# A change to a kernel

A Trainium2 kernel in Tile. Each change is traced through the code before it is run; then its result is given, and at the end why.

## The inputs

From the reference program:

~~~python
D_MODEL = 1024
BATCH = 1
SEQ = 256
DEPTH = 2
N_MIXERS = 2
N_CONV_LAYERS = (DEPTH + 1) // 2
N_MLA_LAYERS = DEPTH // 2
N_DENSE_LAYERS = (DEPTH + 1) // 2
N_MOE_LAYERS = DEPTH // 2
CONV_WIDTH = 3
N_HEADS = 8
QK_NOPE_DIM = 128
QK_ROPE_DIM = 64
QK_HEAD_DIM = QK_NOPE_DIM + QK_ROPE_DIM
V_HEAD_DIM = 128
Q_LORA_RANK = 384
KV_LORA_RANK = 256
ROPE_THETA = 10000.0
Q_BLOCK = 128
D_FF_DENSE = 2816
N_EXPERTS = 8
TOP_K = 2
D_FF_EXPERT = 2048
EPS = 1e-6
DEPTH_2 = 1
HEAD_DIM = 64
A_Q_HEADS = 8
A_KV_HEADS = 2
A_GROUP = A_Q_HEADS // A_KV_HEADS
B_HEADS = 4
B_V_DIM = 2 * HEAD_DIM
A_Q = A_Q_HEADS * HEAD_DIM
A_KV = A_KV_HEADS * HEAD_DIM
B_QK = B_HEADS * 2 * HEAD_DIM
B_V = B_HEADS * B_V_DIM
MIX_WIDTH = A_Q + B_V
IN_WIDTH = A_Q + 2 * A_KV + 2 * B_QK + B_V
D_FF = 4 * D_MODEL
GRID_W = 64
REL_BUCKETS = 32
REL_MAX_DIST = 128
_drawn_inputs = setup_inputs
def setup_inputs(seed=0):
    out = dict(first_inputs(seed))
    for name, value in second_inputs(seed + 1).items():
        if name != "x":
            out[name + "_2"] = value
    return out
def setup_inputs(seed=0):
    import zlib
    import numpy as np
    out = dict(_drawn_inputs(seed))
    spreads = {}
    factors = {'mla_q_a_norm': 8.0,
     'mla_kv_a_norm': 5.695,
     'mla_q_norm': 8.0,
     'mla_k_norm': 7.214,
     'a_q_norm_g_2': 8.0,
     'a_k_norm_g_2': 8.0,
     'b_k_norm_g_2': 10.461,
     'lambda_q1_2': 8.717,
     'lambda_k2_2': 24.414,
     'b_q_norm_g_2': 2.696,
     'b_subln_g_2': 5.709,
     'mlp_norm_g_2': 2.717}
    for name, (base, spread) in spreads.items():
        noise = np.random.default_rng([zlib.crc32(name.encode()), seed]).standard_normal(out[name].shape)
        drawn = base * np.exp(spread * noise) if base else spread * noise
        out[name] = __import__('jax').numpy.asarray(drawn.astype(out[name].dtype))
    for name, factor in factors.items():
        out[name] = (out[name] * factor).astype(out[name].dtype)
    return out
~~~

## The kernel

This version passes the check below. Parts that the changes do not touch are left out, as marked.

~~~python
import math
from contextlib import ExitStack, contextmanager
import numpy as np
import concourse.bass as bass
import concourse.tile as tile
from concourse import mybir
from concourse._compat import with_exitstack
F32 = mybir.dt.float32
F32R = mybir.dt.float32r
BF16 = mybir.dt.bfloat16
I32 = mybir.dt.int32
AF = mybir.ActivationFunctionType
OP = mybir.AluOpType
AX = mybir.AxisListType
P = 128
T = 256
D = 1024
KD = D // P
EPS = 1e-6
NEG = float(np.finfo(np.float32).min)
H, NOPE, ROPE, QK, DV = 8, 128, 64, 192, 128
QL, KL = 384, 256
FF = 2816
E, FE = 8, 2048
FF2 = 4096
LAMBDA_INIT = 0.8 - 0.6 * math.exp(-0.3 * 0)
RAW_BUFS = 7
UNIT_BUFS = 5
AHEAD = 1
MORE_BUFS = 3
IN_ORDER = (512, 0, 768, 1280, 256, 1024, 1536, 1792, 2048)
OUT_AT = (10, 12, 13)
OUT_ORDER = (0, 512, 256, 768)
@with_exitstack
def block_kernel(ctx: ExitStack, tc: tile.TileContext, i, out):
    nc = tc.nc
    const = ctx.enter_context(tc.tile_pool(name="const", bufs=1))
    small = ctx.enter_context(tc.tile_pool(name="small", bufs=2))
    raws = ctx.enter_context(tc.tile_pool(name="raws", bufs=RAW_BUFS))
    units = ctx.enter_context(tc.tile_pool(name="units", bufs=UNIT_BUFS))
    acts = ctx.enter_context(tc.tile_pool(name="acts", bufs=2))
    hts = ctx.enter_context(tc.tile_pool(name="hts", bufs=1))
    psum = ctx.enter_context(tc.tile_pool(name="psum", bufs=8, space=bass.MemoryType.PSUM))
    dram = ctx.enter_context(tc.tile_pool(name="dram", bufs=1, space=bass.MemoryType.DRAM))
    def bank(name="bank"):
        return psum.tile([P, 512], F32, tag="b", name=name)
    def mm(o, lhsT, rhs, start, stop):
        return nc.tensor.matmul(o, lhsT, rhs, start=start, stop=stop)
    def blocks(n, width=P):
        return [slice(k * width, (k + 1) * width) for k in range(n)]
    x = const.tile([P, 2, D], F32, name="x")
    for ns in blocks(2, 512):
        nc.sync.dma_start(x[:, 0, ns], i["x"][0, :P, ns])
    def row_bcast(pool, src, n, name, queue=nc.scalar, **kw):
        t = pool.tile([P, n], F32, name=name, **kw)
        queue.dma_start(t, bass.AP(tensor=src.tensor, offset=src.offset, ap=[[0, P], [1, n]]))
        return t
    gain_rows = iter([i["norm_mix"][0], i["norm_ffn"][0], i["norm_mix"][1], i["norm_ffn"][1],
                      i["attn_norm_g_2"][0], i["mlp_norm_g_2"][0]])
    def next_gain(queue=nc.scalar):
        src = next(gain_rows, None)
        return None if src is None else row_bcast(acts, src, D, "gain", queue, bufs=1)
    gain = []
    first_gain = next(gain_rows)
    for ns in blocks(2, 512):
        nc.sync.dma_start(x[:, 1, ns], i["x"][0, P:, ns])
    @contextmanager
    def behind(*instructions):
        with ExitStack() as stack:
            for ins in instructions:
                stack.enter_context(tc.issue_after(ins.ins))
            yield
    fence, halves = [], []
    more, turn = [], [0]
    def load(src, a, b):
        pool = raws
        if more:
            pool = more[0] if turn[0] % (RAW_BUFS + MORE_BUFS) >= RAW_BUFS else raws
            turn[0] += 1
        t = pool.tile([P, 2048], F32, tag="raw", name="raw")
        v = t[:, : a * b].rearrange("p (a b) -> p a b", a=a)
        nc.sync.dma_start(v, src.rearrange("(a p) b -> p a b", p=P))
        return v
    def split(v):
        a, b = v.shape[1], v.shape[2]
        hi = units.tile([P, 1024], F32R, tag="hi", name="w_hi")
        lo = units.tile([P, 1024], F32R, tag="lo", name="w_lo")
        hv = hi[:, : a * b].rearrange("p (a b) -> p a b", a=a)
        lv = lo[:, : a * b].rearrange("p (a b) -> p a b", a=a)
        with behind(*fence):
            halves[:] = [nc.scalar.copy(hv, v),
                         nc.vector.tensor_tensor(lv, v, hv.bitcast(F32), op=OP.subtract)]
        return hv, lv
    def rows_of(w, order=None):
        for c in order or range(0, w.shape[0], 256):
            v = load(w[c : c + 256, :], 2, D)
            for k in range(2):
                yield split(v[:, k : k + 1])
    def columns_of(w):
        for c in range(0, w.shape[1], 256):
            v = load(w[:, c : c + 256], KD, 256)
            for fs in blocks(2):
                yield split(v[:, :, fs])
    def chunks(n):
        wide = n // 512
        cuts = [512] * (wide - 1) + [n % 512] * (n % 512 > 0) + [512]
        return [slice(sum(cuts[:k]), sum(cuts[: k + 1])) for k in range(len(cuts))]
    def chunk_of(w, cs):
        width = cs.stop - cs.start
        for rs in blocks(width // 256, D * 256 // width):
            v = load(w[rs, cs], 2048 // width, width)
            for k in blocks(2, 1024 // width):
                yield split(v[:, k])
    def up_and_down(ups, w_down, part=chunk_of):
        lower = rows_of(w_down)
        behind = 0
        for cs in chunks(w_down.shape[0]):
            for u in ups:
                yield from part(u, cs)
            for _ in range(behind):
                yield next(lower)
            behind = (cs.stop - cs.start) // P
        yield from lower
# ... lines 124 to 126 left out
        for _ in range(0, KD, 2):
# ... lines 128 to 169 left out
    def get():
        while len(ready) <= AHEAD:
            ready.append(next(stream, None))
        return ready.pop(0)
    def prepare(n):
        while len(ready) < n:
            ready.append(next(stream))
    def hilo(hi, lo, src, scale=None):
        if scale is None:
            nc.scalar.copy(hi, src)
            nc.vector.tensor_tensor(lo, src, hi.bitcast(F32), op=OP.subtract)
        else:
            nc.scalar.activation(hi, src, AF.Copy, scale=scale)
            nc.vector.scalar_tensor_tensor(lo, src, scale, hi.bitcast(F32), op0=OP.mult, op1=OP.subtract)
    def mm3(o, a_hi, a_lo, w_hi, w_lo, start, stop):
        mm(o, a_hi, w_hi, start, False)
        mm(o, a_lo, w_hi, False, False)
        mm(o, a_hi, w_lo, False, stop)
    def proj_T(h, fresh=False):
        o = bank().rearrange("p (f t) -> p f t", f=2)
        for f in range(2):
            hi, lo = get()
            late, early = ((hi, h[1]), (lo, h[0])) if fresh and f == 0 else ((lo, h[0]), (hi, h[1]))
            for k in range(KD):
                mm(o[:, f], hi[:, k], h[0][:, k], k == 0, False)
            for k in range(KD):
                mm(o[:, f], early[0][:, k], early[1][:, k], False, False)
            for k in range(KD):
                mm(o[:, f], late[0][:, k], late[1][:, k], False, k == KD - 1)
        return o
    def proj(h, width, fresh=None, midway=None):
        n = 1024 // width
        banks = [bank()[:, :width] for _ in range(2)]
# ... lines 203 to 211 left out
        for k0 in range(0, KD, n):
# ... lines 213 to 220 left out
    def new_acc():
        return [[bank("acc") for _ in range(2)] for _ in range(2)]
    def down(acc, parts, first=False, last=0, done=None, midway=None):
        def one(t, n, a, k, w, start, stop):
            ts, ns = slice(t * P, (t + 1) * P), slice(n * 512, (n + 1) * 512)
            mm3(acc[t][n], a[0][:, k, ts], a[1][:, k, ts], w[0][:, 0, ns], w[1][:, 0, ns], start, stop)
# ... lines 227 to 242 left out
    ident = const.tile([P, P], F32, name="ident")
# ... lines 244 to 246 left out
    mhalf = const.tile([P, 32], F32, name="mhalf")
    nc.vector.memset(mhalf, -0.5)
    warm = const.tile([P, 1], F32, name="warm")
    nc.scalar.activation(warm, mhalf[:, 0:1], AF.Square)
    cols = const.tile([P, 64], F32, name="cols")
    col_of = {}
    def turn_rows(rows, r, n):
        b = bank()
        nc.tensor.transpose(b[:, :n], rows, ident[:n, :n])
        nc.vector.tensor_copy(cols[:, r : r + n], b[:, :n])
    def columns(pool):
        rows = pool.tile([5, P], F32, name="rows")
        r = 0
        for name, src, n in (
            ("gq", i["mla_q_norm"][0][0:NOPE], 1), ("gk", i["mla_k_norm"][0][0:NOPE], 1),
            ("sub", i["b_subln_g_2"][0], 1), ("bq", i["b_q_norm_g_2"][0], 1), ("bk", i["b_k_norm_g_2"][0], 1),
        ):
# ... lines 264 to 275 left out
    def col(name):
        r0, n = col_of[name]
        return cols[:, r0 : r0 + n]
    def power(ms, m):
        rs = small.tile([P, 32], F32, name="rs")
        nc.gpsimd.tensor_tensor(rs[:, :m], ms, mhalf[:, :m], op=OP.pow)
        return rs[:, :m]
    def h_pair(name="hT"):
        t = hts.tile([P, KD, 2, T], F32R, tag="hT", name=name)
        return t[:, :, 0], t[:, :, 1]
    def first_norm(g):
        hi, lo = h_pair()
        xn = acts.tile([P, 2, D], F32, tag="xn", name="xn", bufs=1)
        factors = []
        for t in range(2):
            ss = small.tile([P, 2], F32, name="ss")
            for n, ns in enumerate(blocks(2, 512)):
                nc.scalar.activation(xn[:, t, ns], x[:, t, ns], AF.Square, accum_out=ss[:, n : n + 1])
            ms = small.tile([P, 1], F32, name="ms")
# ... lines 295 to 298 left out
        for t, ts in enumerate(blocks(2)):
# ... lines 300 to 312 left out
        return hi, lo
    def turned_in(hi, lo, src, k0, n):
        v = bank()[:, : n * P].rearrange("p (k t) -> p k t", k=n)
        for k, ks in enumerate(blocks(n)):
            nc.tensor.transpose(v[:, k], src[:, ks], ident)
        copy = nc.scalar.copy(hi[:, k0 : k0 + n], v)
        return lambda: (copy, nc.vector.tensor_tensor(lo[:, k0 : k0 + n], v, hi[:, k0 : k0 + n].bitcast(F32),
                                                      op=OP.subtract))
    class Entry:
        def __init__(self):
            self.both = hts.tile([P, KD, 2, T], F32R, tag="hT", name="hT")
            self.h = self.both[:, :, 0], self.both[:, :, 1]
            self.xg = acts.tile([P, 2, D], F32, tag="xn", name="xg", bufs=1)
            self.ss, self.ms, self.rs = (small.tile([P, 2], F32, name=n) for n in ("ss", "ms2", "rs2"))
        def half(self, t, acc=None):
            if t:
                self.second = acc
            else:
                self.enter(0, acc)
        def finish(self):
            self.enter(1, self.second)
            gain[0] = next_gain()
        def enter(self, t, acc):
            g, ts = gain[0], blocks(2)[t]
            left = []
            for n, ns in enumerate(blocks(2, 512)):
                if acc is not None:
                    nc.vector.tensor_tensor(x[:, t, ns], x[:, t, ns], acc[n], op=OP.add)
                nc.vector.tensor_tensor(self.xg[:, t, ns], x[:, t, ns], g[:, ns], op=OP.mult)
                left.append(turned_in(*(v[:, :, ts] for v in self.h), self.xg[:, t, ns], 4 * n, 4))
            for rest in left:
                fence[:] = rest()
            junk = acts.tile([P, D], BF16, tag="sg", name="junk")
            nc.scalar.activation(junk, x[:, t], AF.Square, accum_out=self.ss[:, t : t + 1])
            ms = self.ms[:, t : t + 1]
            nc.vector.tensor_scalar(ms, self.ss[:, t : t + 1], 1.0 / D, EPS, op0=OP.mult, op1=OP.add)
            nc.gpsimd.tensor_tensor(self.rs[:, t : t + 1], ms, mhalf[:, :1], op=OP.pow)
    mla_const = ExitStack()
    latent = mla_const.enter_context(tc.tile_pool(name="latent", bufs=1))
    mla_tab = latent.tile([P, 2, 4, 64], F32, name="mla_tab")
    axial_tab = const.tile([P, 2, 4, 64], F32, name="axial_tab")
    causal = latent.tile([P, 384], F32, name="causal")
    low_gain = latent.tile([P, QL + KL], F32, name="low_gain")
    lam = const.tile([P, 2], F32, name="lam")
    nlam = const.tile([P, 1], F32, name="nlam")
    wide_d = dram.tile([P, 4, 512], F32, name="wide_d")
    def mla_tables(pool):
        invf = row_bcast(pool, i["c_invf"], 32, "invf")
        posi = pool.tile([P, 2], I32, name="posi")
# ... lines 362 to 369 left out
        posf = pool.tile([P, 2], F32, name="posf")
        nc.vector.tensor_copy(posf, posi)
        angles = pool.tile([P, 2, 2, 32], F32, name="angles")
# ... lines 373 to 375 left out
        turns = pool.tile([P, 2, 32], F32, name="turns")
        whole = pool.tile([P, 2, 32], I32, name="whole")
# ... lines 378 to 385 left out
        over = pool.tile([P, 2, 32], F32, name="over")
# ... lines 387 to 395 left out
        sines = pool.tile([P, 2, 2, 32], F32, name="sines")
        nc.scalar.activation(sines, angles, AF.Sin)
        sin, cos = sines[:, 0], sines[:, 1]
        nsin = pool.tile([P, 2, 32], F32, name="nsin")
# ... lines 400 to 409 left out
    def axial_tables(pool):
        axcs = pool.tile([P, 2, 2, 64], F32, name="axcs")
# ... lines 412 to 423 left out
    def bias_rows(pool):
        rb = pool.tile([32, 4], F32, name="rb")
        nc.scalar.dma_start(rb, i["rel_bias_2"])
        onehot = pool.tile([32, 512], F32, name="onehot")
        nc.scalar.dma_start(onehot, i["c_bucket"])
        yield
        wide = pool.tile([4, 512], F32, name="wide")
        b = bank()
        mm(b[:4], rb, onehot, True, True)
        nc.vector.tensor_copy(wide, b[:4])
        nc.scalar.dma_start(wide_d.rearrange("p h c -> h p c"), wide[:, None, :].to_broadcast([4, P, 512]))
    def lambda_sums(pool):
        lams = [row_bcast(pool, i[f"lambda_{n}_2"][0], 64, f"lam_{n}") for n in ("q1", "k1", "q2", "k2")]
        yield
        lj = pool.tile([P, 64], F32, name="lj")
        for s in range(2):
            nc.vector.scalar_tensor_tensor(lj, lams[2 * s], 1.0, lams[2 * s + 1], op0=OP.mult, op1=OP.mult,
                                           accum_out=lam[:, s : s + 1])
    def negated_lambda():
        nc.scalar.activation(lam, lam, AF.Exp)
        nc.vector.tensor_tensor(nlam, lam[:, 1:2], lam[:, 0:1], op=OP.subtract)
        nc.vector.tensor_scalar(nlam, nlam, -LAMBDA_INIT, None, op0=OP.add)
    wr_hi, wr_lo = (const.tile([P, KD, E], F32R, name=f"wr_{s}") for s in ("hi", "lo"))
    def router_parts(pool):
        wr = pool.tile([P, KD, E], F32, name="wr")
        nc.scalar.dma_start(wr, i["moe_router"][0].rearrange("(k p) e -> p k e", p=P))
        yield
        hilo(wr_hi, wr_lo, wr)
    with tc.tile_pool(name="conv", bufs=2) as cp:
        row = cp.tile([1, D], F32, name="row", bufs=1)
        nc.scalar.dma_start(row, bass.AP(tensor=first_gain.tensor, offset=first_gain.offset, ap=[[D, 1], [1, D]]))
        rows = cp.tile([24, P], F32, name="rows", bufs=1)
        nc.scalar.dma_start(rows, i["conv_w"][0].rearrange("k (r p) -> (k r) p", p=P))
        one = cp.tile([1, P], F32, name="one", bufs=1)
        nc.vector.memset(one, 1.0)
        g = [bank() for _ in range(2)]
        for b, ns in zip(g, blocks(2, 512)):
# ... lines 461 to 464 left out
        y = [cp.tile([P, KD, T], F32R, name=f"y_{s}", bufs=1) for s in ("hi", "lo")]
        for f0 in range(0, KD, 2):
            pc = proj_T(h, f0 == 0)
            c_sb = cp.tile([P, 2, T], F32, name="c_sb")
# ... lines 469 to 473 left out
            v = cp.tile([P, 2, T + 2], F32, name="v")
            nc.vector.memset(v[:, :, 0:2], 0.0)
            nc.vector.tensor_tensor(v[:, :, 2:], c_sb, pu, op=OP.mult)
            cv = cp.tile([P, 2, T], F32, name="cv")
# ... lines 478 to 484 left out
            yv = cp.tile([P, 2, T], F32, name="yv")
# ... lines 486 to 488 left out
        entry = Entry()
        down(acc, [(y, k) for k in range(KD)], True, 4, entry.half)
    def ffn(n_ff, make, done):
        acc, waiting, turn = None, [], None
        sizes = [cs.stop - cs.start for cs in chunks(n_ff)]
        parts = lambda made, size: [(made, k) for k in range(size // P)]
        for n, size in enumerate(sizes):
            first_turn = turn
            turn = make(size, n == 0, (lambda: waiting.append(first_turn())) if n == 1 else None)
            if n:
                acc = acc or new_acc()
                down(acc, parts(waiting.pop(0), sizes[n - 1]), n == 1, midway=lambda: waiting.append(turn()))
        down(acc, parts(waiting.pop(0), size), False, 4, done)
    def new_parts(pool, shape):
        return [pool.tile(shape, F32R, name=f"a_{s}") for s in ("hi", "lo")]
    def token_major(pool, made, width):
        n = width // P
        a = [v[:, :n] for v in new_parts(pool, [P, 4, T])]
        for t, ts in enumerate(blocks(2)):
            turned_in(a[0][:, :, ts], a[1][:, :, ts], made[t], 0, n)()
        return a
    h, rs = entry.h, entry.rs
    with tc.tile_pool(name="parts0", bufs=2) as parts, tc.tile_pool(name="tables", bufs=1) as tp:
# ... lines 512 to 514 left out
        def gated(width, first, midway):
            pg = proj(h, width, entry.finish if first else None, midway)
            sg = [acts.tile([P, 512], F32, tag="sg", name="sg")[:, :width] for _ in range(2)]
# ... lines 518 to 528 left out
        def leave(t, acc):
            if t == 0:
                later.append(Entry())
            later[0].half(t, acc)
        ffn(FF, gated, leave)
    entry = later[0]
    h, ms, rs = entry.h, entry.ms, entry.rs
    with tc.tile_pool(name="mla", bufs=1) as mp, tc.tile_pool(name="heads", bufs=2) as hp:
        acc = new_acc()
        cut = ((0, QL), (QL, KL + ROPE))
        for k0 in range(0, KD, 4):
# ... lines 540 to 548 left out
        room = acts.tile([P, 2, D], F32, tag="xn", name="room", bufs=1)
        kr, junk = (room[:, :, c : c + ROPE] for c in (640, 704))
        low = [mp.tile([P, 5, T], F32R, name=f"low_{s}") for s in ("hi", "lo")]
        cqT, ckvT = ([v[:, c] for v in low] for c in (slice(0, 3), slice(3, 5)))
        for t, ts in enumerate(blocks(2)):
# ... lines 554 to 559 left out
        ss = mp.tile([P, 4], F32, name="ss4")
        low_ms = mp.tile([P, 2, 2], F32, name="low_ms")
        low_junk = acts.tile([P, D], BF16, tag="sg", name="junk")
# ... lines 563 to 565 left out
        eps_ms = mp.tile([P, 2], F32, name="eps_ms")
# ... lines 567 to 570 left out
        rkv = mp.tile([P, 2], F32, name="rkv")
        nc.gpsimd.tensor_tensor(rkv, low_ms[:, 1], mhalf[:, :2], op=OP.pow)
        krs = mp.tile([P, 2], F32, name="krs")
        nc.vector.tensor_tensor(krs, low_ms[:, 1], rkv, op=OP.mult)
        nc.vector.tensor_tensor(krs, krs, rs, op=OP.mult)
        ssr = mp.tile([P, 2], F32, name="ssr")
# ... lines 577 to 581 left out
        nc.vector.tensor_scalar(low_ms[:, 0], low_ms[:, 0], QK * EPS, None, op0=OP.mult)
        def rotate(dst, src, tab, n, tmp):
            a, b = (v[:, None, :].to_broadcast([P, n, 64]) for v in tab)
            nc.vector.tensor_tensor(tmp, src, a, op=OP.mult)
            nc.vector.tensor_tensor(dst[:, :, 0:32], src[:, :, 32:64], b[:, :, 0:32], op=OP.mult)
            nc.vector.tensor_tensor(dst[:, :, 32:64], src[:, :, 0:32], b[:, :, 32:64], op=OP.mult)
            nc.gpsimd.tensor_tensor(dst, dst, tmp, op=OP.add)
        kr1 = mla_tab[:, :, 2:3]
        krt = mp.tile([P, 1, ROPE], F32, name="krt")
        for t in range(2):
            rotate(kr1[:, t], kr[:, t, None, :], (mla_tab[:, t, 2], mla_tab[:, t, 3]), 1, krt)
        oT = [mp.tile([P, H, T], F32R, name=f"o_{s}") for s in ("hi", "lo")]
        def two_heads(p):
# ... lines 595 to 604 left out
            ss = hp.tile([P, 2, 2, 2], F32, name="ss8")
            q_sb = hp.tile([P, 2, 384], F32, name="q_sb")
# ... lines 607 to 618 left out
            r8 = hp.tile([P, 2, 2, 2], F32, name="r8")
# ... lines 620 to 622 left out
            v_sb = acts.tile([P, 512], F32, tag="sg", name="v_sb").rearrange("p (t h d) -> p t h d", t=2, h=2)
# ... lines 624 to 634 left out
            qT = hp.tile([P, 3, T], F32, name="qT")
            kT = hp.tile([P, 3, T], F32, name="kT")
# ... lines 637 to 655 left out
            for hh, b in enumerate(banks):
                s = hp.tile([P, 384], F32, name="s", bufs=4)
                mx = hp.tile([P, 2], F32, name="mx", bufs=4)
                sm = hp.tile([P, 2], F32, name="sm", bufs=4)
# ... lines 660 to 667 left out
            for s, sm in probs:
                late[1] = nc.vector.reciprocal(sm, sm)
                share = hp.tile([P, 2, P], F32, name="share", bufs=4)
# ... lines 671 to 674 left out
            for (s, sm), share in zip(probs, shares):
# ... lines 676 to 678 left out
                pT = hp.tile([P, 384], F32, name="pT", bufs=4)
# ... lines 680 to 687 left out
        def advance(tasks):
            for task in list(tasks):
                if next(task, tasks) is tasks:
                    tasks.remove(task)
        acc = None
# ... lines 693 to 695 left out
        while step < H // 2 or tasks:
            if step < H // 2:
                tasks.append(two_heads(step))
            if step == H // 2 + 4:
                negated_lambda()
                acc = new_acc()
                fence[:] = late
                down(acc, [(oT, k) for k in range(4)], True)
            advance(tasks)
            step += 1
        entry = Entry()
        down(acc, [(oT, k) for k in range(4, 8)], False, 4, entry.half)
    mla_const.close()
    with ExitStack() as moe:
        room_y = moe.enter_context(tc.tile_pool(name="raws2", bufs=MORE_BUFS))
        more.append(room_y)
        ep = moe.enter_context(tc.tile_pool(name="moe", bufs=1))
        slots = ep.tile([P, T], F32, name="slots")
        nc.gpsimd.iota(slots, pattern=[[1, T]], base=-4096, channel_multiplier=0, allow_small_or_imprecise_dtypes=True)
        pos = ep.tile([P, 2, E], F32, name="pos")
        gate = ep.tile([P, 2, E, 2], F32, name="gate")
        most_i = ep.tile([P, 1], I32, name="most_i")
        h_hi, h_lo = (ep.tile([P, 2, D], F32R, name=f"h_{s}") for s in ("hi", "lo"))
        NC = FE // 512
        with tc.tile_pool(name="route", bufs=1) as rp:
            ones = rp.tile([P, P], BF16, name="ones")
            nc.gpsimd.memset(ones, 1.0)
            before = rp.tile([P, P], BF16, name="before")
            nc.gpsimd.affine_select(before, ones, pattern=[[1, P]], base=0, channel_multiplier=-1,
                                    compare_op=OP.is_gt, fill=0.0)
            least = rp.tile([P, 2, E, E], F32, name="least")
            nc.gpsimd.memset(least, 0.0)
            nc.gpsimd.affine_select(least, least, pattern=[[0, 2], [1, E], [-1, E]], base=0, channel_multiplier=0,
                                    compare_op=OP.is_gt, fill=float(np.finfo(np.float32).tiny))
            h, xn, rs = entry.h, entry.xg, entry.rs
            pl = bank()[:, : 2 * E].rearrange("p (t e) -> p t e", t=2)
            halved = []
            for t, ts in enumerate(blocks(2)):
                if t:
                    entry.finish()
                for j, (s, w) in enumerate(((0, wr_hi), (0, wr_lo), (1, wr_hi))):
                    for k in range(KD):
                        mm(pl[:, t], h[s][:, k, ts], w[:, k], j + k == 0, j == 2 and k == KD - 1)
                halved = [nc.scalar.copy(h_hi[:, t], xn[:, t])]
                nc.gpsimd.tensor_tensor(h_lo[:, t], xn[:, t], h_hi[:, t].bitcast(F32), op=OP.subtract)
            lg = rp.tile([P, 2, E], F32, name="lg")
            nc.vector.tensor_copy(lg, pl)
            me = lg[:, :, :, None].to_broadcast([P, 2, E, E])
            other = lg[:, :, None, :].to_broadcast([P, 2, E, E])
            ahead = rp.tile([P, 2, E, E], F32, name="ahead")
            nc.vector.tensor_tensor(ahead, other, me, op=OP.subtract)
            nc.vector.tensor_tensor(ahead, ahead, least, op=OP.is_ge)
            rank = rp.tile([P, 2, E], F32, name="rank")
            nc.vector.tensor_reduce(rank, ahead, axis=AX.X, op=OP.add)
            selb = rp.tile([P, 2, E], BF16, name="selb")
            nc.vector.tensor_scalar(selb, rank, 2.0, None, op0=OP.is_lt)
            pp = bank()[:, : 3 * E].rearrange("p (t e) -> p t e", t=3)
            mm(pp[:, 2], ones, selb[:, 0], True, False)
            mm(pp[:, 2], ones, selb[:, 1], False, True)
            mm(pp[:, 0], before, selb[:, 0], True, True)
            mm(pp[:, 1], ones, selb[:, 0], True, False)
            mm(pp[:, 1], before, selb[:, 1], False, True)
            most = rp.tile([P, 1], F32, name="most")
            nc.vector.tensor_reduce(most, pp[:, 2], axis=AX.X, op=OP.max)
            nc.vector.tensor_copy(most_i, most)
            nc.vector.scalar_tensor_tensor(pos, selb, -4096.0, pp[:, 0:2], op0=OP.mult, op1=OP.add)
            def gates(name):
                mx = rp.tile([P, 2], F32, name=f"mx_{name}")
                nc.vector.tensor_reduce(mx, lg, axis=AX.X, op=OP.max, negate=True)
                nc.vector.tensor_tensor(mx, mx, rs, op=OP.mult)
                sm = rp.tile([P, 2, 2], F32, name=f"sm_{name}")
                eg = rp.tile([P, 2, E], F32, name=f"eg_{name}")
                for t in range(2):
                    nc.scalar.activation(eg[:, t], lg[:, t], AF.Exp, bias=mx[:, t : t + 1], scale=rs[:, t : t + 1],
                                         accum_out=sm[:, 0, t : t + 1])
                nc.vector.reciprocal(sm[:, 0], sm[:, 0])
                for t in range(2):
                    nc.vector.scalar_tensor_tensor(eg[:, t], eg[:, t], sm[:, 0, t : t + 1], selb[:, t],
                                                   op0=OP.mult, op1=OP.mult)
                nc.vector.tensor_reduce(sm[:, 1], eg, axis=AX.X, op=OP.add)
                nc.vector.reciprocal(sm[:, 1], sm[:, 1])
                for t in range(2):
                    nc.vector.tensor_scalar(gate[:, t, :, 0], eg[:, t], sm[:, 1, t : t + 1], None, op0=OP.mult)
                    nc.vector.tensor_copy(gate[:, t, :, 1], rs[:, t : t + 1].to_broadcast([P, E]))
            chosen = [None]
            def choice(e0):
                pick = ep.tile([P, 2, 2, P], F32R, name="pick", bufs=2)
                for t in range(2):
                    chosen[0] = nc.vector.tensor_tensor(pick[:, t], slots[:, None, :P].to_broadcast([P, 2, P]),
                                                        pos[:, t, e0 : e0 + 2, None].to_broadcast([P, 2, P]),
                                                        op=OP.is_equal)
                return pick
            def the_rest():
# ... lines 789 to 791 left out
                with tc.If(n_most > P, label="rest"):
                    gates("rest")
                    with tc.For_i(0, E * NC) as g:
                        e, c = g // NC, g % NC
                        pick2 = ep.tile([P, 2, P], F32, tag="pick", name="pick2", bufs=2)
                        put2 = ep.tile([P, T], F32, tag="put", name="put2", bufs=2)
                        g2 = ep.tile([P, 2], F32, tag="gslot", name="g2", bufs=2)
                        room = hts.tile([P, 4, D], F32, tag="hT", name="room")
                        x2, y2 = room[:, 0].rearrange("p (k s) -> p k s", k=KD), room[:, 1]
                        a2, sg = room[:, 2, :512].rearrange("p (f s) -> p f s", f=4), room[:, 3, 512:]
                        def streamed(src, k):
                            w = (room[:, 2, 512:], room[:, 3, :512])[k % 2]
                            nc.gpsimd.dma_start(w, src)
                            return w
                        for t in range(2):
# ... lines 807 to 809 left out
                        for t, ts in enumerate(blocks(2)):
                            nc.tensor.transpose(b[:, ts], pick2[:, t], ident)
                        nc.vector.tensor_copy(put2, b[:, :T])
                        ge = ep.tile([P, 2, 1, 2], F32, tag="ge", name="ge", bufs=1)
                        nc.vector.tensor_copy(ge, gate[:, :, bass.ds(e, 1)])
# ... lines 815 to 817 left out
                        nc.vector.tensor_copy(g2, b[:, 0:2])
                        for k0 in range(0, KD, 4):
                            v = bank().rearrange("p (k s) -> p k s", k=4)
                            for k in range(4):
                                ks = slice((k0 + k) * P, (k0 + k + 1) * P)
                                for t in range(2):
                                    mm(v[:, k], xn[:, t, ks], pick2[:, t], t == 0, t == 1)
                            nc.vector.tensor_copy(x2[:, k0 : k0 + 4], v)
                        both = []
                        for w_all in (wg_all, wu_all):
                            b = bank()
                            for k, ks in enumerate(blocks(KD)):
                                w = streamed(w_all[bass.ds(e, 1), ks, bass.ds(c * 512, 512)]
                                             .rearrange("e p f -> p (e f)"), k)
                                mm(b, x2[:, k], w, k == 0, k == KD - 1)
                            both.append(b)
                        nc.scalar.activation(sg, both[0], AF.Silu, scale=g2[:, 1:2])
                        nc.vector.scalar_tensor_tensor(sg, both[1], g2[:, 1:2], sg, op0=OP.mult, op1=OP.mult)
# ... lines 836 to 838 left out
                        nc.vector.tensor_copy(a2, bt.rearrange("p (f s) -> p f s", f=4))
                        yb = [bank("yb") for _ in range(2)]
                        for f in range(4):
                            for n, ns in enumerate(blocks(2, 512)):
                                w = streamed(wd_all[bass.ds(g * 512 + f * P, P), ns], n)
                                mm(yb[n], a2[:, f], w, f == 0, f == 3)
                        for n, ns in enumerate(blocks(2, 512)):
                            nc.vector.tensor_scalar(y2[:, ns], yb[n], g2[:, 0:1], None, op0=OP.mult)
                        for t, ts in enumerate(blocks(2)):
                            for ns in blocks(2, 512):
                                b = bank()
                                mm(b, put2[:, ts], y2[:, ns], True, True)
                                nc.vector.tensor_tensor(x[:, t, ns], x[:, t, ns], b, op=OP.add)
            tc.mark_branch_hint_location("rest")
            pick = choice(0)
            the_rest()
            x_hi, x_lo = h_pair("xT")
            fence[:] = [*halved, *chosen]
            gates("all")
        parts = moe.enter_context(tc.tile_pool(name="parts1", bufs=2))
        def gather(pick):
            for src, dst, copy in ((h_hi, x_hi, nc.scalar.copy), (h_lo, x_lo, nc.vector.tensor_copy)):
                for k0 in range(0, KD, 2):
                    v = bank().rearrange("p (k s) -> p k s", k=2)
                    for k in range(2):
                        ks = slice((k0 + k) * P, (k0 + k + 1) * P)
                        for t in range(2):
                            mm(v[:, k], src[:, t, ks], pick[:, t].rearrange("p e s -> p (e s)"), t == 0, t == 1)
                    copy(dst[:, k0 : k0 + 2], v)
        def placing(pick, e):
            put = ep.tile([P, T], F32R, name="put", bufs=2)
            gslot = ep.tile([P, 2], F32, name="gslot", bufs=2)
            b = bank()
            for t, ts in enumerate(blocks(2)):
                nc.tensor.transpose(b[:, ts], pick[:, t, e % 2].bitcast(F32), ident)
            for t in range(2):
                mm(b[:, T : T + 2], pick[:, t, e % 2].bitcast(F32), gate[:, t, e], t == 0, t == 1)
            nc.scalar.copy(put, b[:, :T])
            nc.vector.tensor_copy(gslot, b[:, T : T + 2])
            return put, gslot
        def wide(xe):
            b = bank()
            for k0 in range(0, KD, 2):
                w = get()
                for k in range(2):
                    mm3(b, xe[0][:, k0 + k], xe[1][:, k0 + k], w[0][:, k], w[1][:, k], k0 + k == 0, k0 + k == KD - 1)
            return b
        def gated_y(place, yb, last):
            y = room_y.tile([P, 2, D], F32R, tag="raw", name="y") if last else \
                acts.tile([P, 2, D], F32R, tag="xn", name="y", bufs=1)
            for n, ns in enumerate(blocks(2, 512)):
                hilo(y[:, 0, ns], y[:, 1, ns], yb[n], place[1][:, 0:1])
            return place[0], y
        def scatter(put, y, done=None):
            places = [(t, n) for t in range(2) for n in range(2)]
            last = []
            for t, n in sorted(places, key=lambda v: v if done else v[::-1]):
                ts, ns = blocks(2)[t], blocks(2, 512)[n]
                b = bank()
                with behind(*last):
                    mm(b, put[:, ts], y[:, 0, ns], True, False)
                    product = mm(b, put[:, ts], y[:, 1, ns], False, True)
                    add = nc.vector.tensor_tensor(x[:, t, ns], x[:, t, ns], b, op=OP.add)
                if done:
                    last = [product, add]
                if done and n == 1:
                    done(t)
        gather(pick)
        a = yb = place = done = None
        for g in range(E * NC + 1):
            e, c = divmod(g, NC)
            if g < E * NC:
                xe = [v[:, :, blocks(2)[e % 2]] for v in (x_hi, x_lo)]
                if c == 0:
                    new_place = placing(pick, e)
                bg = wide(xe)
                sg = acts.tile([P, 512], F32, tag="sg", name="sg")
# ... lines 916 to 919 left out
            if done is not None:
                scatter(*done)
                done = None
            if g:
                c0 = (g - 1) % NC
                if c0 == 0:
                    yb = [bank("yb") for _ in range(2)]
                for k in range(4):
                    w = get()
                    for n, ns in enumerate(blocks(2, 512)):
                        mm3(yb[n], a[0][:, k], a[1][:, k], w[0][:, 0, ns], w[1][:, 0, ns],
                            c0 + k == 0, c0 == NC - 1 and k == 3)
                if g == E * NC:
                    prepare(3)
                if c0 == NC - 1:
                    done = gated_y(place, yb, g == E * NC)
            if g < E * NC:
                if c == 0:
                    place = new_place
                if c == NC - 1 and e % 2 == 1 and e + 1 < E:
                    pick = choice(e + 1)
                    gather(pick)
# ... lines 942 to 945 left out
                hilo(a[0], a[1], bt.rearrange("p (f s) -> p f s", f=4))
        entry = Entry()
        def enter(t):
            entry.half(t)
            prepare(4)
        scatter(*done, enter)
    h, ms, norm_rs = entry.h, entry.ms, entry.rs
    with tc.tile_pool(name="two", bufs=1) as bp, tc.tile_pool(name="heads2", bufs=2) as hp:
        aqT = bp.tile([P, 4, T], F32, name="aqT")
        akT = bp.tile([P, 2, T], F32, name="akT")
        bqT = bp.tile([P, 4, T], F32, name="bqT")
        bkT = bp.tile([P, 4, T], F32, name="bkT")
        va = bp.tile([P, 2, P], F32, name="va")
        vb = bp.tile([P, 2, 512], F32, name="vb")
        raq = bp.tile([P, 2, 2, 4], F32, name="raq")
        rbq = bp.tile([P, 2, 2, 4], F32, name="rbq")
        mT = [bp.tile([P, KD, T], F32R, name=f"m_{s}") for s in ("hi", "lo")]
        eps_ms = bp.tile([P, 2, 2], F32, name="eps_ms")
        bias = []
        def rest_of_entry():
            entry.finish()
            for n, eps in enumerate((EPS, 64 * EPS)):
                nc.vector.tensor_scalar(eps_ms[:, n], ms, eps, None, op0=OP.mult)
            bias.append(acts.tile([P, 2, 4, T], F32, tag="xn", name="bias", bufs=1))
            for t in range(2):
                nc.scalar.dma_start(
                    bias[0][:, t],
                    bass.AP(tensor=wide_d.tensor, offset=wide_d.offset + 255 - t * P,
                            ap=[[2047, P], [512, 4], [1, T]]))
        def columns_in():
            o = bank().rearrange("p (t c) -> p t c", t=2)
            ws = (get(), get())
            for t, ts in enumerate(blocks(2)):
                if t and not bias:
                    rest_of_entry()
                for k in range(KD):
                    w = ws[k // 4]
                    mm3(o[:, t], h[0][:, k, ts], h[1][:, k, ts], w[0][:, k % 4], w[1][:, k % 4], k == 0, k == KD - 1)
            return o
        def square_sums(v, n):
            sq = hp.tile([P, 2, n, 64], F32, name="sq", bufs=1)
            nc.scalar.activation(sq, v, AF.Square)
            ss = hp.tile([P, 2, n], F32, name="ss64")
            nc.vector.tensor_reduce(ss, sq, axis=AX.X, op=OP.add)
            return ss
        def power_of(dst, ss, a, n):
            for t in range(2):
                nc.vector.tensor_scalar(ss[:, t], ss[:, t], a, eps_ms[:, n, t : t + 1], op0=OP.mult, op1=OP.add)
            n = ss.shape[2]
            nc.gpsimd.tensor_tensor(dst, ss, mhalf[:, : 2 * n].rearrange("p (t h) -> p t h", t=2), op=OP.pow)
        def rotate2(dst, src, tab, n):
            tmp = hp.tile([P, 2, n, 64], F32, name="tmp2", bufs=1)
            for t in range(2):
                nc.vector.tensor_tensor(tmp[:, t], src[:, t], axial_tab[:, t, tab, None, :].to_broadcast([P, n, 64]),
                                        op=OP.mult)
                sv = axial_tab[:, t, tab + 1].rearrange("p (a s d) -> p a s d", a=2, s=2)
                dv, xv = (z[:, t].rearrange("p h (a s d) -> p h a s d", a=2, s=2) for z in (dst, src))
                for s in range(2):
                    nc.vector.tensor_tensor(dv[:, :, :, s], xv[:, :, :, 1 - s],
                                            sv[:, None, :, s].to_broadcast([P, n, 2, 16]), op=OP.mult)
            nc.gpsimd.tensor_tensor(dst, dst, tmp, op=OP.add)
        def turn(dst, y, copy):
            v = bank().rearrange("p (j t) -> p j t", j=2)
            for t, ts in enumerate(blocks(2)):
                for j in range(2):
                    nc.tensor.transpose(v[:, j, ts], y[:, t, j], ident)
            copy(dst, v)
        def keys_a():
            o = columns_in()
# ... lines 1015 to 1019 left out
            rs = hp.tile([P, 2, 2], F32, name="rs2")
            power_of(rs, ss, 1.0 / 64, 0)
            y = hp.tile([P, 2, 2, 64], F32, name="yk", bufs=1)
            rotate2(y, v, 2, 2)
            yd = hp.tile([P, 2, 2, 2, 64], F32, name="yd", bufs=1)
            for c in range(2):
                nc.vector.tensor_tensor(yd[:, :, :, c], y, rs[:, :, :, None].to_broadcast([P, 2, 2, 64]), op=OP.mult)
            yield
            turn(akT, yd.rearrange("p t j c d -> p t j (c d)"), nc.scalar.copy)
        def queries_a(u):
            o = columns_in()
            v = o.rearrange("p t (h d) -> p t h d", h=4)
            ss = square_sums(v, 4)
            yield
            power_of(raq[:, u], ss, 1.0, 1)
            y = hp.tile([P, 2, 4, 64], F32, name="yq")
            rotate2(y, v, 0, 4)
            yield
            turn(aqT[:, 2 * u : 2 * u + 2], y.rearrange("p t (j c) d -> p t j (c d)", j=2), nc.vector.tensor_copy)
        def queries_b(u):
            o = columns_in()
            v = o.rearrange("p t (h d) -> p t h d", h=4)
            ss = square_sums(v, 4)
            y = hp.tile([P, 2, 256], F32, name="yq")
            nc.scalar.copy(y, o)
            yield
            power_of(rbq[:, u], ss, 1.0, 1)
            yield
            turn(bqT[:, 2 * u : 2 * u + 2], y.rearrange("p t (j c) -> p t j c", j=2), nc.vector.tensor_copy)
        def keys_b(u):
            o = columns_in()
            v = o.rearrange("p t (h d) -> p t h d", h=4)
            ss = square_sums(v, 4)
            yield
            rs = hp.tile([P, 2, 4], F32, name="rs4")
            power_of(rs, ss, 1.0 / 64, 0)
            y = hp.tile([P, 2, 4, 64], F32, name="yq")
            nc.vector.tensor_tensor(y, v, rs[:, :, :, None].to_broadcast([P, 2, 4, 64]), op=OP.mult)
            yield
            turn(bkT[:, 2 * u : 2 * u + 2], y.rearrange("p t (j c) d -> p t j (c d)", j=2),
                 lambda d, s: nc.scalar.activation(d, s, AF.Copy, scale=col("bk")))
        def values_b(u):
            o = columns_in()
            for t in range(2):
                nc.scalar.activation(vb[:, t, u * 256 : (u + 1) * 256], o[:, t], AF.Copy, scale=norm_rs[:, t : t + 1])
            yield
        def scores(qT, kT, j, jk):
            res = [bank().rearrange("p (t k) -> p t k", t=2) for _ in range(2)]
            for t, ts in enumerate(blocks(2)):
                for c, rows in enumerate(blocks(2, 64)):
                    mm(res[c][:, t], qT[rows, j, ts], kT[rows, jk], True, True)
            return res
        def turned(s, copy):
            v = bank().rearrange("p (k q) -> p k q", k=2)
            for t, ts in enumerate(blocks(2)):
                for k, ks in enumerate(blocks(2)):
                    nc.tensor.transpose(v[:, k, ts], s[:, t, ks], ident)
            pT = hp.tile([P, 2, T], F32, name="pT", bufs=3)
            copy(pT, v)
            return pT
        def heads_a(j):
            probs = []
            for c, b in enumerate(scores(aqT, akT, j, j // 2)):
                s = hp.tile([P, 2, T], F32, name="s", bufs=5)
                rq = raq[:, j // 2, :, 2 * (j % 2) + c]
                mx = hp.tile([P, 2], F32, name="mx", bufs=4)
                nc.vector.tensor_reduce(mx, b, axis=AX.X, op=OP.max, negate=True)
                nc.vector.tensor_tensor(mx, mx, rq, op=OP.mult)
                sm = hp.tile([P, 2], F32, name="sm", bufs=4)
# ... lines 1089 to 1105 left out
        def heads_b(hh):
            probs = []
            for c, b in enumerate(scores(bqT, bkT, hh, hh)):
                s = hp.tile([P, 2, T], F32, name="s", bufs=5)
                rq = rbq[:, hh // 2, :, 2 * (hh % 2) + c]
                mx = hp.tile([P, 2], F32, name="mx", bufs=4)
                sm = hp.tile([P, 2], F32, name="sm", bufs=4)
# ... lines 1113 to 1135 left out
            ss = hp.tile([P, 2], F32, name="ssb")
            mb = hp.tile([P, 2, P], F32, name="mb")
# ... lines 1138 to 1140 left out
            rs = hp.tile([P, 2], F32, name="rsb")
# ... lines 1142 to 1148 left out
        at = {0: [keys_a()], 1: [queries_a(0)], 2: [queries_b(0)], 3: [keys_b(0), heads_a(0)],
              4: [queries_a(1), heads_a(1)], 5: [queries_b(1), heads_b(0)], 6: [keys_b(1), heads_b(1)],
              7: [values_b(0), heads_a(2)], 8: [values_b(1), heads_a(3), heads_b(2)], 9: [heads_b(3)]}
# ... lines 1152 to 1162 left out
        entry = Entry()
        down(acc, [(mT, k) for k in (6, 7)], False, 2, entry.half)
    with tc.tile_pool(name="parts2", bufs=2) as parts:
        def squared(width, first, midway):
# ... lines 1167 to 1169 left out
            for f0 in range(0, width // P, 2):
# ... lines 1171 to 1181 left out
                r = acts.tile([P, 2, T], F32, tag="sg", name="r")
# ... lines 1183 to 1188 left out
        def store(t, acc):
            if t == 0:
                nc.vector.reciprocal(entry.rs, entry.ms)
            for n, ns in enumerate(blocks(2, 512)):
                nc.vector.scalar_tensor_tensor(x[:, t, ns], acc[n], entry.rs[:, t : t + 1], x[:, t, ns],
                                               op0=OP.mult, op1=OP.add)
                nc.sync.dma_start(out[0, t * P : (t + 1) * P, ns], x[:, t, ns])
# ... lines 1196 to 1214 left out
_INS = [
# ... lines 1216 to 1221 left out
def kernel(**inputs):
# ... lines 1223 to 1227 left out
    for name, a in given.items():
        arrays[f"in_{name}_dram"] = a
        aps[name] = nc.dram_tensor(f"in_{name}_dram", a.shape, mybir.dt.from_np(a.dtype), kind="ExternalInput").ap()
    out = nc.dram_tensor("out_0_dram", (1, T, D), F32, kind="ExternalOutput").ap()
# ... lines 1232 to 1236 left out
~~~

## The check

Each version is built for the chip and then run in the instruction-level simulator with its race detector on. The run must end, and the outputs must be finite and agree with the reference within bounds. A version can fail by a data race, a semaphore race, a deadlock, NaN or inf, wrong values, a read of memory that it has not written, or a refusal by the build. The simulator fills memory that was never written with NaN and refuses most reads of bytes that still belong to an earlier tile. Tile gives a tile its slot at its first write; tiles of one tag take their slots in the order in which the code first writes them, while other ready work may be reordered; a deadlock over slots is found when the kernel is built.

## Change 1, to the kernel above

~~~diff
--- before.py
+++ after.py
@@ -794,7 +794,7 @@
                     with tc.For_i(0, E * NC) as g:
                         e, c = g // NC, g % NC
                         pick2 = ep.tile([P, 2, P], F32, tag="pick", name="pick2", bufs=2)
-                        put2 = ep.tile([P, T], F32, tag="put", name="put2", bufs=2)
+                        put2 = ep.tile([P, T], F32, tag="put", name="put2", bufs=3)
                         g2 = ep.tile([P, 2], F32, tag="gslot", name="g2", bufs=2)
                         room = hts.tile([P, 4, D], F32, tag="hT", name="room")
                         x2, y2 = room[:, 0].rearrange("p (k s) -> p k s", k=KD), room[:, 1]
@@ -857,16 +857,16 @@
             gates("all")
         parts = moe.enter_context(tc.tile_pool(name="parts1", bufs=2))
         def gather(pick):
-            for src, dst, copy in ((h_hi, x_hi, nc.scalar.copy), (h_lo, x_lo, nc.vector.tensor_copy)):
+            for src, dst in ((h_hi, x_hi), (h_lo, x_lo)):
                 for k0 in range(0, KD, 2):
                     v = bank().rearrange("p (k s) -> p k s", k=2)
                     for k in range(2):
                         ks = slice((k0 + k) * P, (k0 + k + 1) * P)
                         for t in range(2):
                             mm(v[:, k], src[:, t, ks], pick[:, t].rearrange("p e s -> p (e s)"), t == 0, t == 1)
-                    copy(dst[:, k0 : k0 + 2], v)
+                    nc.scalar.copy(dst[:, k0 : k0 + 2], v)
         def placing(pick, e):
-            put = ep.tile([P, T], F32R, name="put", bufs=2)
+            put = ep.tile([P, T], F32R, name="put", bufs=3)
             gslot = ep.tile([P, 2], F32, name="gslot", bufs=2)
             b = bank()
             for t, ts in enumerate(blocks(2)):
@@ -883,28 +883,27 @@
                 for k in range(2):
                     mm3(b, xe[0][:, k0 + k], xe[1][:, k0 + k], w[0][:, k], w[1][:, k], k0 + k == 0, k0 + k == KD - 1)
             return b
-        def gated_y(place, yb, last):
-            y = room_y.tile([P, 2, D], F32R, tag="raw", name="y") if last else \
-                acts.tile([P, 2, D], F32R, tag="xn", name="y", bufs=1)
+        def gated_y(place, yb, odd):
+            y = (room_y if odd else acts).tile([P, 2, D], F32R, tag="raw" if odd else "xn", name="y",
+                                               **({} if odd else {"bufs": 1}))
             for n, ns in enumerate(blocks(2, 512)):
                 hilo(y[:, 0, ns], y[:, 1, ns], yb[n], place[1][:, 0:1])
             return place[0], y
-        def scatter(put, y, done=None):
-            places = [(t, n) for t in range(2) for n in range(2)]
-            last = []
-            for t, n in sorted(places, key=lambda v: v if done else v[::-1]):
-                ts, ns = blocks(2)[t], blocks(2, 512)[n]
-                b = bank()
-                with behind(*last):
-                    mm(b, put[:, ts], y[:, 0, ns], True, False)
-                    product = mm(b, put[:, ts], y[:, 1, ns], False, True)
-                    add = nc.vector.tensor_tensor(x[:, t, ns], x[:, t, ns], b, op=OP.add)
-                if done:
-                    last = [product, add]
-                if done and n == 1:
-                    done(t)
+        def rows_back(rows, halves):
+            banks = [[bank() for _ in range(2)] for _ in halves]
+            for last, (put, y) in enumerate(rows):
+                for t, pair in zip(halves, banks):
+                    for s in range(2):
+                        for b, ns in zip(pair, blocks(2, 512)):
+                            mm(b, put[:, blocks(2)[t]], y[:, s, ns], last + s == 0, last + s == 2)
+            return banks
+        def scatter(rows):
+            for t in range(2):
+                for b, ns in zip(rows_back(rows, (t,))[0], blocks(2, 512)):
+                    nc.vector.tensor_tensor(x[:, t, ns], x[:, t, ns], b, op=OP.add)
         gather(pick)
-        a = yb = place = done = None
+        a = yb = place = None
+        rows = []
         for g in range(E * NC + 1):
             e, c = divmod(g, NC)
             if g < E * NC:
@@ -917,9 +916,9 @@
                 nc.scalar.activation(sg, bg, AF.Silu, scale=slot_rs)
                 bu = wide(xe)
                 nc.vector.scalar_tensor_tensor(sg, bu, slot_rs, sg, op0=OP.mult, op1=OP.mult)
-            if done is not None:
-                scatter(*done)
-                done = None
+            if len(rows) == 2:
+                scatter(rows)
+                rows = []
             if g:
                 c0 = (g - 1) % NC
                 if c0 == 0:
@@ -929,10 +928,9 @@
                     for n, ns in enumerate(blocks(2, 512)):
                         mm3(yb[n], a[0][:, k], a[1][:, k], w[0][:, 0, ns], w[1][:, 0, ns],
                             c0 + k == 0, c0 == NC - 1 and k == 3)
-                if g == E * NC:
-                    prepare(3)
                 if c0 == NC - 1:
-                    done = gated_y(place, yb, g == E * NC)
+                    prepare(2)
+                    rows.append(gated_y(place, yb, len(rows) == 1))
             if g < E * NC:
                 if c == 0:
                     place = new_place
@@ -945,10 +943,9 @@
                 a = new_parts(parts, [P, 4, P])
                 hilo(a[0], a[1], bt.rearrange("p (f s) -> p f s", f=4))
         entry = Entry()
-        def enter(t):
-            entry.half(t)
-            prepare(4)
-        scatter(*done, enter)
+        for t, banks in enumerate(rows_back(rows, (0, 1))):
+            entry.half(t, banks)
+        prepare(4)
     h, ms, norm_rs = entry.h, entry.ms, entry.rs
     with tc.tile_pool(name="two", bufs=1) as bp, tc.tile_pool(name="heads2", bufs=2) as hp:
         aqT = bp.tile([P, 4, T], F32, name="aqT")
~~~

### Trace

1. The diff, hunk by hunk.
 - `put2` in `the_rest`: tag "put" of `ep`, `bufs` 2 to 3.
 - `gather`: the `h_lo` to `x_lo` copy moves from `nc.vector.tensor_copy` to `nc.scalar.copy`; same banks, same slices.
 - `placing`: `put`, tag "put", `bufs` 2 to 3; `gslot` stays at 2.
 - `gated_y`: the second tile of a pair comes from `room_y` (tag "raw"), the first from `acts` (tag "xn", one buffer).
 - `scatter` becomes `rows_back` plus adds: two experts accumulate in one bank, four matmuls per bank.
 - Loop: `done` becomes the list `rows`, emptied at length 2; `prepare(2)` at every expert's end replaces `prepare(3)` on the last trip.
 - Tail: four banks go to `entry.half`, then `prepare(4)` once.

2. Tag "put". Both sites now say `bufs=3`, so the tag is consistent, and `[P, T]` at 4 bytes is 1024 bytes per slot. Growth is 1 KiB per partition. The large terms are raws 56, units 40, hT 16, acts about 16, constants about 12, raws2 24, h_hi/h_lo 16, pick 4, put 3, slots 1 and `parts1` 8 KiB, near 196 with small tiles on top. The Trainium skill's SBUF page leaves about 208 KiB usable. The margin is larger than the growth.

3. The loop by hand, with NC = 4 and E = 8. `placing` runs at g = 4e; `gated_y` for expert e runs at g = 4(e+1).
 - g=0: put0. g=4: put1, then row 0 is appended (`len(rows)` was 0, so `acts`).
 - g=8: put2 while put0 and put1 are live, three slots; then row 1 (`len(rows)` was 1, so `room_y`).
 - g=9: `len(rows) == 2`, `scatter(rows)`, list emptied; put0 and put1 end.
 - g=12: put3 and row 2. g=16: put4 beside put2 and put3; row 3. g=17: scatter.
 - g=20: put5 and row 4. g=24: put6 beside put4 and put5; row 5. g=25: scatter.
 - g=28: put7 and row 6. g=32: the list has one entry, so no scatter; row 7 is appended from `room_y`. The tail takes rows 6 and 7.
 Every expert is added once, and the peak of three puts equals the three slots.

4. Does `gslot` with two slots still suffice? Only `put` goes into `rows` (`return place[0], y`). gslot e is last read in the printed lines by `gated_y` at g = 4(e+1), where gslot e+1 already exists. gslot e+2 comes four trips later. Lines 916 to 919 define `slot_rs` and are left out, but the diff does not touch them. Two slots hold.

5. The y tiles. y0 takes the only "xn" slot at g=4 and is read at g=9; the next "xn" tile is y2 at g=12. The slot's earlier owner, the MoE entry's `xg`, is read by the `h_hi`/`h_lo` copies and in the branch, all before. y1 holds a "raw" slot of `room_y` from g=8 to g=9. Both kinds are `[P, 2, D]`, 8192 bytes, the size of a raw tile.

6. Can y1 in `room_y` close a cycle with the weight loads? `load` sends three turns in ten to `room_y`, which has three slots. Trip g=9 draws eight units, about four loads, before `scatter`, so three of them may land there while y1 is live. Two slots remain. A raw tile ends after its two `split` calls, and those wait only for unit slots freed by `wide` matmuls, never for the scatter. In the other direction, y1 needs one free slot; everything written before it has been split in code, except at most one half-used tile. Its inputs `yb` come from earlier loads only. Should a later load wait for y1 itself, the scatter has no data input from `bg` or `bu`, and the scheduler may move it forward. No cycle results.

7. `ready` counts. `get` leaves one unit. `prepare(2)` makes two, and the next `get` finds `len(ready)` 2, draws none and leaves one. The order of units is unchanged. Before the tail two are ready, then `prepare(4)` makes four, under `UNIT_BUFS = 5`. The pool `moe` therefore closes with the same four units ready as before, hence the same stream position. The line that stops use of `more[0]` is not printed (`weight_parts` is partly left out), but the stream's position at the close is the same.

8. Flags of `rows_back`. (last, s) runs (0,0), (0,1), (1,0), (1,1); start holds only at sum 0, stop only at sum 2. Could one start clear another group's bits? The Trainium skill's PSUM page says a first matmul clears its whole 2 KiB bank on the quadrants written. Each group here fills its own `[P, 512]` bank, so interleaving four groups leaves the others alone. `y[:, s, ns]` gives `[P, 512]`, and `put[:, blocks(2)[t]]` gives `[P, 128]`; all operands are F32R in SBUF.

9. Values of the pair sum. The bank receives put0·(hi+lo) + put1·(hi+lo), then one add into `x`. The old code added the two separately; only fp32 rounding differs. Each `put` is kept with its own y by the tuple, so neither expert's slots are used for the other.

10. `gather` on ScalarE. Reading PSUM and writing SBUF is legal there, and the `x_hi` path has the same operand types. With a 0/1 `pick` each value is one `h_lo` element, or zero for an empty slot. WAR against the `wide` reads of `x_lo` runs through the tile history whatever engine writes. Closed.

11. Banks in the tail. `rows_back(rows, (0, 1))` fills four. `yb` is freed by `hilo` in `gated_y`, which must finish before y7 can be read. y6's products start early, four plus two `yb` banks make six of eight, or seven while `bt` of g=31 is still live. `enter(0)` adds two for `turned_in` and frees the first pair. `self.second` keeps two until `rest_of_entry`; there `o`, the second pair and two transposed banks make five. No trip exceeds eight.

12. Tail handoff. `entry.half(0, banks)` runs `enter(0, acc)`, which adds `acc[n]` to `x` before forming `xg`; `half(1, ...)` stores the pair and `entry.finish()` adds it later. Each half is added exactly once. `xg` needs the "xn" slot of y6: both halves' products with y6 precede, and they wait for nothing that needs `xg`. `both` needs the hT slot of `xT`, last read at g=31. `fence` is set by `enter(0)` before `prepare(4)`, so those splits queue behind copies that depend only on earlier units.

13. Removed waits. `behind(*last)` gave NoSync edges for order on one engine, not data safety. The RAW from matmul to add and the chain of adds on `x[:, t, ns]` come from tile history. The name `halves` inside `rows_back` is a parameter and does not touch the outer list; `rows` rebinds a name whose conv tile is no longer needed in any printed line.

14. Weighing. No printed line leads to a fault. The riskiest new access is y1 sharing "raw" of `room_y` with the loads; it closes because `split` releases raw tiles independently of the scatter. Next is the three-deep life of `put`, closed by `bufs=3` with scatters at g = 9, 17 and 25. Residual risk lies in exact space and the unseen stream lines. The forecast is that the version passes.

Verdict before the run: it passes the check (chance of passing: 87 in 100).

### Result

The version passed the check. It also gave the right result on a Trainium2 chip.

## Why change 1 passed

A near version deadlocked:

~~~text
DeadlockException: Deadlock detected!
Tile gain_9140 (needed by I-9141, InstDMACopy from kernel.py::56) is waiting for a slot of tag 'gain' (without tag= or offset=, a tile's tag is its name) of pool 'acts' (bufs=1); all of that tag's slots are held by gain_3715.
Tile xg_9017 (needed by I-9032, InstTensorTensor from kernel.py::341) is waiting for a slot of tag 'xn' of pool 'acts' (bufs=1); all of that tag's slots are held by y_8513.
[cut]
~~~

From that version to this one:

~~~diff
--- before.py
+++ after.py
@@ -890,14 +890,15 @@
                 hilo(y[:, 0, ns], y[:, 1, ns], yb[n], place[1][:, 0:1])
             return place[0], y
-        def rows_back(rows, t):
-            ts, banks = blocks(2)[t], [bank() for _ in range(2)]
-            (put0, y0), (put1, y1) = rows
-            for put, y, s in ((put0, y0, 0), (put0, y0, 1), (put1, y1, 0), (put1, y1, 1)):
-                for b, ns in zip(banks, blocks(2, 512)):
-                    mm(b, put[:, ts], y[:, s, ns], y is y0 and s == 0, y is y1 and s == 1)
+        def rows_back(rows, halves):
+            banks = [[bank() for _ in range(2)] for _ in halves]
+            for last, (put, y) in enumerate(rows):
+                for t, pair in zip(halves, banks):
+                    for s in range(2):
+                        for b, ns in zip(pair, blocks(2, 512)):
+                            mm(b, put[:, blocks(2)[t]], y[:, s, ns], last + s == 0, last + s == 2)
             return banks
         def scatter(rows):
             for t in range(2):
-                for b, ns in zip(rows_back(rows, t), blocks(2, 512)):
+                for b, ns in zip(rows_back(rows, (t,))[0], blocks(2, 512)):
                     nc.vector.tensor_tensor(x[:, t, ns], x[:, t, ns], b, op=OP.add)
         gather(pick)
@@ -943,6 +944,6 @@
                 hilo(a[0], a[1], bt.rearrange("p (f s) -> p f s", f=4))
         entry = Entry()
-        for t in range(2):
-            entry.half(t, rows_back(rows, t))
+        for t, banks in enumerate(rows_back(rows, (0, 1))):
+            entry.half(t, banks)
         prepare(4)
     h, ms, norm_rs = entry.h, entry.ms, entry.rs
~~~

The change could most easily have broken at the tail. There `xg` needs the only "xn" slot of `acts`, held by the even expert's `y`. The line `for t, banks in enumerate(rows_back(rows, (0, 1)))` evaluates `rows_back` before the first `entry.half`. All products of both token halves therefore precede `enter(0)` and take four "b" banks in order. `y` can then be released before `xg` is first written.

The near version ran `rows_back(rows, 0)`, then `entry.half(0, ...)`, then `rows_back(rows, 1)`. The message shows `xg_9017` waiting for "xn", held by `y_8513`. The remaining readers of that `y` are the products of half 1. Their banks are first written after the banks of `turned_in`, whose transposes read `xg`.

The cycle is likely `xg`, `y`, the half 1 banks, the `turned_in` banks, `xg`; the printed message names only the first pair. `gain_9140` waiting on `gain_3715` likely follows, since `enter(1)` still has to read the old gain.

The deciding rule is the check's own: tiles of one tag are first written in code order, although other ready work may move. The in-loop `scatter` may stay half by half because no "xn" tile is created between its halves.

The trace in hindsight. Step 12 decided it: "both halves' products with y6 precede, and they wait for nothing that needs `xg`". It did not spell out the bank order that makes the other order of calls a cycle. Step 14 ranked y1 in `room_y` as riskiest, while the near version broke at the tail's "xn" slot. Step 6 reached a true conclusion with two false reasons. Unit slots are freed not by `wide` matmuls alone: the `mm3(yb[n], ...)` products also read units, and at g=9 their `yb` banks are first written after the banks of `scatter`, so some splits do wait behind the scatter. Nor may the scheduler move `scatter` ahead of `bg` and `bu`, because its banks share tag "b" and are first written after theirs. Had a load needed by `bg` or by the first unit of `bu` been waiting for y1's slot, that would have been a cycle of the same kind as in the near version. It does not arise, because y1 takes one of three slots and the raw tiles in the other two can be split and released in turn, and the scatter at g=9 needs only earlier work. Step 14 repeats the claim that `split` is independent of the scatter. Recounts agree: eight units before the scatter at g=9, three live puts, five banks in `rest_of_entry`, about 196 KiB. The build settles the doubts on space and slots in steps 2, 6 and 11. Step 7 rested partly on the unprinted `weight_parts`, and step 4 on the unprinted definition of `slot_rs`.

To carry over. When a tile is kept alive for several later products and its one-slot tag is next taken by the consumer of the first product, check that every read of the old tile, and the first write of each PSUM bank those reads need, comes in the code before the new tile's first write and before the banks that depend on it.
